# A change to a kernel

A Trainium2 kernel in raw Bass. Each change is traced through the code before it is run; then its result is given, and at the end why.

## The inputs

From the reference program:

~~~python
D_MODEL = 1024
BATCH = 1
SEQ = 256
DEPTH = 1
N_HEADS_ATTN = 8
HEAD_DIM = 64
ATTN_WIDTH = N_HEADS_ATTN * HEAD_DIM
IDX_HEADS = 8
IDX_DIM = 32
TOPK_MAX = 256
Q_BLOCK = 128
CONV_WIDTH = D_MODEL - ATTN_WIDTH
CONV_GROUPS = 8
CONV_K = 3
MIX_WIDTH = ATTN_WIDTH + CONV_WIDTH
ROPE_THETA = 500000.0
ROPE_DIM = HEAD_DIM // 4
D_FF = ((-(-8 * D_MODEL // 3)) + 255) // 256 * 256
DEEPNORM_ALPHA = (2.0 * DEPTH) ** 0.25
DEEPNORM_BETA = (8.0 * DEPTH) ** -0.25
EPS = 1e-5
NEG_INF = -1e30
IN_SPLITS = (ATTN_WIDTH, HEAD_DIM, HEAD_DIM, IDX_HEADS * IDX_DIM, IDX_DIM, IDX_HEADS,
             CONV_WIDTH, CONV_WIDTH, CONV_WIDTH)
IN_COLS = sum(IN_SPLITS)
DEPTH_2 = 2
N_MIXERS = 4
N_PER_MIXER = tuple((DEPTH_2 - m + N_MIXERS - 1) // N_MIXERS for m in range(N_MIXERS))
PLE_DIM = 256
ROPE_THETA_2 = 10000.0
EPS_2 = 1e-6
D_FF_2 = (-((-8 * D_MODEL) // 3) + 255) // 256 * 256
GLA_HEADS = 4
GLA_DK = D_MODEL // 2
GLA_DV = D_MODEL
GLA_HK = GLA_DK // GLA_HEADS
def setup_inputs(seed=0):
    out = dict(first_inputs(seed))
    for name, value in second_inputs(seed + 1).items():
        if name != "x":
            out[name + "_2"] = value
    return out
def setup_inputs(seed=0):
    import zlib
    import numpy as np
    out = dict(_drawn_inputs(seed))
    spreads = {}
    factors = {'ple_norm_2': 5.684,
     'gla_b_gate_f_2': 8.0,
     'gla_b_gate_b_2': 8.0,
     'diff_g_q_2': 3.644,
     'diff_g_k_2': 3.703,
     'diff_lam_q1_2': 2.864,
     'diff_lam_k1_2': 5.567,
     'diff_lam_k2_2': 6.176,
     'diff_g_sub_2': 2.796}
    for name, (base, spread) in spreads.items():
        noise = np.random.default_rng([zlib.crc32(name.encode()), seed]).standard_normal(out[name].shape)
        drawn = base * np.exp(spread * noise) if base else spread * noise
        out[name] = jnp.asarray(drawn.astype(out[name].dtype))
    for name, factor in factors.items():
        out[name] = (out[name] * factor).astype(out[name].dtype)
    return out
~~~

## The kernel

This version passes the check below. Parts that the changes do not touch are left out, as marked.

~~~python
from contextlib import ExitStack
import numpy as np
import concourse.bass as bass
from concourse import mybir
F32 = mybir.dt.float32
F32R = mybir.dt.float32r
ALU = mybir.AluOpType
ACT = mybir.ActivationFunctionType
AX = mybir.AxisListType.X
P = 128
T = 256
D = 1024
KT = D // P
# ... lines 14 to 16 left out
HD = 64
NH = 8
IH, ID = 8, 32
# ... lines 20 to 28 left out
SLAB = 4096
QW = 512
C_K, C_GB = 512, 936
KV = 424
K_V, QI_A, QI_B, KI_WI = (0, 128), (128, 256), (256, 384), (384, 424)
# ... lines 34 to 39 left out
def column_of(rows):
    at, n = {}, 0
    for name, k in rows:
        at[name] = n
        n += k
# ... lines 45 to 53 stand in the diff
        out[:, COL_C[name]:COL_C[name] + a.shape[1]] = a
    p = np.arange(P)
    put("ident", np.eye(P))
    put("blk", (p[:, None] // HD == p[None, :] // HD) * 1.0)
    pos = np.arange(T, dtype=np.float32)
    for tag, width, half, theta in (("q", HD, 8, 500000.0), ("i", ID, 8, 500000.0), ("d", HD, 32, 10000.0)):
        rot = np.zeros((P, P))
        cos, sin = np.ones((P, T)), np.zeros((P, T))
        inv = (theta ** (-(np.arange(half) * 2.0) / (2 * half))).astype(np.float32)
        ang = (pos[None, :] * inv[:, None]).astype(np.float32).astype(np.float64)
        for m in range(P):
            d = m % width
            if d < 2 * half:
                rot[m + half if d < half else m - half, m] = -1.0 if d < half else 1.0
                cos[m], sin[m] = np.cos(ang[d % half]), np.sin(ang[d % half])
        put("rot_" + tag, rot)
        put("cos_" + tag, cos)
        put("sin_" + tag, sin)
    tri = np.where(p[None, :] <= p[:, None], 0.0, NEG)
    put("causal", np.concatenate([tri, np.zeros((P, P)), tri], 1))
# ... lines 74 to 79 stand in the diff
    def __init__(self, name, n, cols, tiles, dmas, by="split", loop=False, ahead=True, ring=True,
                 slot=None):
        self.name, self.n, self.cols, self.tiles, self.dmas = name, n, cols, tiles, dmas
        self.by, self.split, self.loop, self.ahead, self.ring = by, by == "split", loop, ahead, ring
        self.slot = slot
def plan():
    ffn = lambda k: [Phase(f"gate_up{k}", FT // 2, SLAB, 4, 2, loop=True), Phase(f"down{k}", KT, F, 1, 2, loop=True)]
    ple = lambda k: [Phase(f"ple_proj{k}", 1, 2048, 8, 1), Phase(f"ple_gate{k}", 2, SLAB, 4, 1)]
    ada = lambda i: Phase(f"ada{i}", 1, SLAB, 0, 1, by="mod", ahead=False, ring=i < 2, slot=i % 2)
# ... lines 89 to 96 stand in the diff
        Phase("out1", 2, SLAB, 4, 1), *ffn(1), *ple(1),
        Phase("diff_q", 2, SLAB, 4, 1), Phase("diff_k", 2, SLAB, 4, 1), Phase("diff_v", 2, SLAB, 2, 1),
        Phase("out2", 2, SLAB, 4, 1), *ffn(2), *ple(2),
    ]
    slabs = []
    used = {"split": 0, "mod": 0, "direct": 0, "kv": 0, "pe": 0}
    tile = 0
    slot_dmas, last = [0, 0], [None, None]
    for ph in phases:
        ph.s0, ph.j0, ph.tile0, ph.used0 = len(slabs), used["split"] // 4, tile, used[ph.by]
        if ph.slot is None:
            ph.slot = 1 - slot
        ph.landed, ph.free = [], []
# ... lines 110 to 113 left out
                used["direct"] = tile
# ... lines 115 to 121 left out
    for n, ph in enumerate(phases):
        ph.next = next((q for q in phases[n + 1:] if q.split), None) if ph.ahead else None
    return phases
PHASES = plan()
PH = {ph.name: ph for ph in PHASES}
class At:
    def __init__(self, i, it=None, b=None):
        self.i, self.it, self.b = i, it, b
# ... lines 130 to 152 left out
class Steps:
    def __init__(self, eng, own):
        self.eng, self.own, self.n = eng, own, {}
    def seen(self, sem, k=1):
        self.n[sem.name] = self.n.get(sem.name, 0) + k
    def next(self, sem, k=1):
        self.seen(sem, k)
        self.eng.wait_ge(sem, self.n[sem.name])
    def again(self, sem=None, less=0):
        sem = sem or self.own
        wait(self.eng, sem, self.n.get(sem.name, 0) - less)
    def did(self, ins, sem=None):
        sem = sem or self.own
        self.seen(sem)
        ins.then_inc(sem, 1)
    def link(self, ins, sem=None):
        self.did(ins, sem)
        self.again(sem)
class Banks:
    def __init__(self, pe):
        self.pe, self.n, self.last = pe, {}, {}
    def settle(self, b):
        if b.name in self.last:
            self.pe.wait_ge(*self.last[b.name])
    def claim(self, b, sem):
        self.settle(b)
        self.n[sem.name] = self.n.get(sem.name, 0) + 1
        self.last[b.name] = (sem, self.n[sem.name])
        return self.n[sem.name]
    def skip(self, b, sem, total):
        self.n[sem.name] = max(self.n.get(sem.name, 0), total)
        self.last[b.name] = (sem, total)
def build(nc, a, out):
    ctx = ExitStack()
    with ctx:
# ... lines 188 to 191 left out
        place = {}
        def sb(name, words, dt=F32, at=None):
            o = taken[0] if at is None else at
            if at is None:
                taken[0] += (words + 7) // 8 * 8
            assert o + words <= ARENA, (name, o + words)
            place[name] = o
            return nc.alloc_sbuf_tensor_at(name, [P, words], dt, offset=BASE + 4 * o)
        raw = [sb(f"raw{i}", SLAB) for i in range(2)]
        whi = [sb(f"whi{i}", SLAB, F32R) for i in range(2)]
        wlo = [sb(f"wlo{i}", SLAB, F32R) for i in range(2)]
        const = sb("const", NC)
        ones = sb("ones", P)
        cols_a, cols_b = sb("cols_a", NA), sb("cols_b", NB)
        mod = sb("mod", 48)
        fold = sb("fold", 48)
        c_act = sb("c_act", 8)
# ... lines 209 to 219 left out
        om = sb("om", KT * T)
# ... lines 221 to 224 left out
        rstd = sb("rstd", T + 2)
        work = sb("work", 2048)
        acthi, actlo = sb("acthi", FT * T, F32R), sb("actlo", FT * T, F32R)
        U = place["acthi"]
# ... lines 229 to 234 stand in the diff
        early = [sb(f"early{i}", SLAB, at=U + 1408 + SLAB * i) for i in range(2)]
        sq, pp = sb("sq", 2048, at=U), sb("pp", 2048, at=U + 4096)
        ln_sq = sb("ln_sq", 2048, at=place["work"])
        rope_in, rope_out = sb("rope_in", 2048, at=U), sb("rope_out", 2048, at=U + 2048)
# ... lines 239 to 277 left out
        G = [ctx.enter_context(nc.psum_tensor(f"gemm{i}", [P, 512], F32)) for i in range(4)]
        X = [ctx.enter_context(nc.psum_tensor(f"aux{i}", [P, 512], F32)) for i in range(4)]
        def sem(name):
            return ctx.enter_context(nc.semaphore(name))
        landed = [sem("landed0"), sem("landed1")]
        part_in, part_used = [sem(f"part_in{i}") for i in range(10)], sem("part_used")
        lam_landed, kv_done, p_trans, p_read = sem("lam_landed"), sem("kv_done"), sem("p_trans"), sem("p_read")
        sq_added = sem("sq_added")
        res_in, mod_set = sem("res_in"), sem("mod_set")
        c_in, res_scaled, sums_ready = sem("c_in"), sem("res_scaled"), sem("sums_ready")
# ... lines 288 to 293 stand in the diff
        tile_done = sem("tile_done")
        dve_read = sem("dve_read")
        act_step, dve_step, pool_step = sem("act_step"), sem("dve_step"), sem("pool_step")
        setup_t, c_ready_t, c_ready, p_in = sem("setup_t"), sem("c_ready_t"), sem("c_ready"), sem("p_in")
        lam_sum, lam_exp = sem("lam_sum"), sem("lam_exp")
        om_ready, ohi_ready, olo_ready = sem("om_ready"), sem("ohi_ready"), sem("olo_ready")
# ... lines 300 to 306 left out
        rope_src, rope_cos, rot_done, rot_read, roped = (
            sem("rope_src"), sem("rope_cos"), sem("rot_done"), sem("rot_read"), sem("roped"))
        v_src, gc_ready, idx_done, relu_done, idx_acc = (
            sem("v_src"), sem("gc_ready"), sem("idx_done"), sem("relu_done"), sem("idx_acc"))
        mixed_ready, mod_done, mod_read = sem("mixed_ready"), sem("mod_done"), sem("mod_read")
# ... lines 312 to 334 left out
        def A(name, t=0, n=1):
            return cols_a[:, COL_A[name] + t:COL_A[name] + t + n]
        def B(name, t=0, n=1):
            return cols_b[:, COL_B[name] + t:COL_B[name] + t + n]
        def tl(buf, t, n=1, w=T):
            if isinstance(t, int):
                return buf[:, t * w:(t + n) * w]
            return buf[:, bass.ds(t * w, n * w)]
# ... lines 343 to 345 left out
        def v3(ap, n):
            return ap.rearrange("p (r n) -> p r n", r=n)
        ident = C("ident")
        MOD_SUM = {**{i: macc0[i] for i in range(4)}, 4: acc_a, 5: acc_b, 6: acc_a, 7: acc_b, 8: acc_c, 9: acc_b,
# ... lines 350 to 353 left out
        def kmaj(w, c0, n, i=0):
            v = w.rearrange("(k p) n -> p k n", p=P)
            return v[:, :, c0 + i * n:c0 + (i + 1) * n] if isinstance(i, int) else v[:, :, bass.ds(i * n + c0, n)]
        def flat(slot, k, n):
            buf = raw[slot] if isinstance(slot, int) else slot
            return buf[:, 0:k * n].rearrange("p (k n) -> p k n", k=k)
        w_in, ada = a["w_in"][0], a["w_ada"][0]
        gla_in, diff_in = a["gla_w_in_2"][0], a["diff_w_in_2"][0]
        def columns(w, c0):
            return lambda i, slot: [(flat(slot, KT, 512), kmaj(w, c0, 512, i))]
        def gate_up(wg, cg, wu, cu):
            def srcs(i, slot):
                v = raw[slot][:, :].rearrange("p (k g n) -> p k g n", k=KT, g=2)
                return [(v[:, :, 0, :], kmaj(wg, cg, 256, i)), (v[:, :, 1, :], kmaj(wu, cu, 256, i))]
            return srcs
        def down(w):
            def srcs(i, slot):
# ... lines 371 to 380 stand in the diff
        def ada_part(n):
            k = 2 * (n % PARTS)
            return (part[part_of(n)[0]][:, :].rearrange("p (k n) -> p k n", k=2),
                    kmaj(ada, 512 * PART_SLABS[n // PARTS], 512)[:, k:k + 2, :])
        def z_slab(i, slot):
# ... lines 386 to 393 stand in the diff
            "gla_z": z_slab,
            "gla_q": columns(gla_in, 0), "gla_k": columns(gla_in, 512), "gla_v": columns(gla_in, 1024),
            "gla_r": columns(gla_in, 2048), "out1": columns(a["gla_w_out_2"][0], 0),
            "diff_q": columns(diff_in, 0), "diff_k": columns(diff_in, 1024), "diff_v": columns(diff_in, 2048),
            "out2": columns(a["diff_w_out_2"][0], 0),
# ... lines 399 to 411 left out
        def quarters(ph, t):
            early = {1: (4,), 2: (2, 2), 4: (2, 2, 0, 0), 8: (4,) + 7 * (0,)}
# ... lines 414 to 425 left out
        def _(sp):
            sp.dma_start(rows_c[0:KT, :], a["c"][0].rearrange("(r n) -> r n", n=P)).then_inc(c_in, 16)
            sp.dma_start(ident, a["shape_constants"][:, 0:P]).then_inc(c_in, 16)
            def load_part(n):
                if part_of(n)[1]:
                    sp.wait_ge(part_used, n - (7 if n < 16 else 1))
                dst, src = ada_part(n)
# ... lines 433 to 454 stand in the diff
                    if ph.free[0 if at.it is not None else at.i] is not None:
                        by = {f[0] for f in (ph.free[1:] if at.it is not None else [ph.free[at.i]])}
                        assert len(by) == 1
                        done = reader_done[by.pop()]
                        sp.wait_ge(done, at.of([f[1] if f else 0 for f in ph.free]))
                    for dst, src in sources[ph.name](at.i, slot):
                        sp.dma_start(dst, src).then_inc(landed[slot], 16)
                    for more in behind.get((ph.name, at.i), ()) if at.it is None else ():
# ... lines 463 to 469 left out
            for n in range(4):
                sp.wait_ge(out_read, n + 1)
                if n == 3:
                    sp.wait_ge(last_read, 1)
                sp.dma_start(rows_out[:, :, 256 * n:256 * (n + 1)],
                             v3(o_tok[:, :], 2)[:, :, 256 * n:256 * (n + 1)]).then_inc(stored, 16)
            sp.wait_ge(stored, 64)
        @block.gpsimd
        def _(pool):
# ... lines 479 to 482 left out
            def key_cosines():
                pool.wait_ge(const_in, 16)
                pool.wait_ge(rope_src, 2)
                pool.tensor_tensor(tl(rope_out, 7)[0:ID, :], tl(rope_in, 7)[0:ID, :], C("cos_i", T)[0:ID, :], ALU.mult)
                me.did(pool.tensor_tensor(tl(rope_out, 4)[0:HD, :], tl(rope_in, 4)[0:HD, :], C("cos_q", T)[0:HD, :],
                                          ALU.mult), rope_cos)
            def query_cosines(src, t, cos):
                pool.wait_ge(rope_src, src)
# ... lines 491 to 526 left out
            def add_square(m, a0, slots, parity, n=None):
                wait(pool, sq_added, m + a0)
                src = tl(slots, parity)
                if isinstance(m, int) and m == 0:
                    pool.tensor_copy(sq_sum[:, :], src).then_inc(sq_added, 1)
                else:
                    last = isinstance(m, int) and m == KT - 1
                    pool.tensor_tensor(sq_sum[:, :], sq_sum[:, :], src, ALU.add).then_inc(
# ... lines 535 to 562 left out
            def layer_sums(name):
                n = me.n.get(ln_sq_ready.name, 0)
                for t in range(1, KT - 1):
                    pool.wait_ge(dve_read, FIRST_RES[name] + t + 1)
# ... lines 567 to 574 left out
            pool.wait_ge(tile_done, PH["down0"].tile0)
# ... lines 576 to 602 left out
                me.did(pool.tensor_tensor(v3(d_t1[:, :], 2), v3(tl(buf, t, 2), 2), bc(C("cos_d", T), 2),
                                          ALU.mult), qk_cos)
# ... lines 605 to 610 left out
        def _(act):
# ... lines 612 to 629 left out
            def split(ph, at, q):
                slot, w = (ph.slot + at.parity) % 2, ph.cols // 4
                hslot = (ph.j0 + at.parity) % 2
                if q == 0:
                    act.wait_ge(landed[slot], at.of(ph.landed))
                act.activation(whi[hslot][:, q * w:(q + 1) * w], raw[slot][:, q * w:(q + 1) * w],
                               ACT.Copy).then_inc(hi_ready, 1)
            def ahead(ph, at, q):
# ... lines 638 to 643 left out
            def high_and_square(m, o, a0, src, hi, slots, parity):
                wait(act, om_ready, m + (o + 1))
                act.activation(tl(hi, m), src, ACT.Copy).then_inc(ohi_ready, 1)
                wait(act, sq_added, m + (a0 - 1))
                act.activation(tl(slots, parity), tl(res, m), ACT.Square).then_inc(sq_ready, 1)
            def next_seen():
                for sem_ in (om_ready, ohi_ready, sq_ready):
# ... lines 651 to 666 left out
            def roots(pairs, scale, e, done=stat_done, ready=sd_ready):
# ... lines 668 to 671 left out
                for bank, dst in pairs:
                    me.did(act.activation(dst, dst, ACT.Exp, scale=-0.5), ready)
            def squares(groups, src, buf):
                for g in groups:
                    me.next(mixed_ready, 2)
                    me.did(act.activation(tl(buf, 2 * g, 2), tl(src, 2 * g, 2), ACT.Square), sq_ready)
            def group_root(groups, src, buf, scale, e, banks, then=None):
                squares(groups, src, buf)
                if then:
# ... lines 681 to 689 stand in the diff
                def after(at, t, tiles):
                    m = at.lin(t, tiles)
                    wait(act, dve_read, m + (freed + 1))
                    act.activation(tl(ln_sq, m), tl(res, m), ACT.Square, scale=D ** -0.5).then_inc(ln_sq_ready, 1)
# ... lines 694 to 712 left out
            def split_all(name, free=None, qs=range(4)):
                if free:
                    wait(act, tile_done, PH[free].tile0 + 4)
                for q in qs:
                    split(PH[name], At(0), q)
            def take(name, t, dst, ready):
                wait(act, tile_done, PH[name].tile0 + t + 1)
# ... lines 720 to 728 left out
            for n, (bank, dst) in enumerate(((G[0][:, 0:T], tl(rope_in, 4)), (G[1][0:40, 0:T], tl(rope_in, 7)[0:40, :]),
                                             (G[2][:, 0:T], tl(rope_in, 5)), (G[3][:, 0:T], tl(rope_in, 6)))):
                act.wait_ge(kv_done, n + 1)
# ... lines 732 to 735 left out
            me.did(act.activation(v3(vtok[:, :], 2)[:, :, HD:72], tok[:, :, HD:72], ACT.Copy,
                                  scale=IH ** -0.5 * ID ** -0.5), v_src)
# ... lines 738 to 758 left out
            def group_squares(g, ready, n):
                act.wait_ge(ready, n)
# ... lines 761 to 775 left out
            def beside_head(i):
                if i in (5, 6):
                    act.wait_ge(part_used, 12)
# ... lines 779 to 810 left out
            def layer_norm(n, squares):
# ... lines 812 to 816 left out
                wait(act, tile_done, PH["out0" if n == 0 else "down0"].tile0 + 8)
# ... lines 818 to 826 left out
                for t in range(KT + 1):
                    if t < KT:
                        me.did(act.activation(tl(res, t), tl(res, t), ACT.Identity, bias=b[:, t:t + 1],
                                              scale=g[:, t:t + 1]), res_ready)
# ... lines 831 to 833 left out
            def ffn(k):
# ... lines 835 to 852 left out
                early = lambda at, t: high_and_square(at.i, o, a0, tl(om, at.i), ohi, dsq, at.parity)
# ... lines 854 to 894 left out
            for h in range(GH + 1):
# ... lines 896 to 898 left out
                if h == 0:
                    wait(act, tile_done, PH["gla_r"].tile0 + 8)
# ... lines 901 to 906 left out
            def ple(k):
# ... lines 908 to 918 left out
                early = k == 1
# ... lines 920 to 977 left out
        def _(dve):
# ... lines 979 to 1005 left out
            def prep(make, order=range(KT), free=None, hi=ohi, lo=olo):
                if free:
                    wait(dve, tile_done, free)
                def rest(t):
                    me.next(ohi_ready)
                    me.did(low_part(t, tl(om, t), hi, lo), olo_ready)
                last = None
                for t in order:
                    me.did(make(t), om_ready)
                    if last is not None:
                        rest(last)
                    last = t
                rest(last)
# ... lines 1019 to 1025 stand in the diff
                        dve.wait_ge(early_in[i - 2][k // 4], 16)
                    w, c = src[:, 512 * k:512 * (k + 1)], c_act[:, k:k + 1]
                    if k == 0:
# ... lines 1029 to 1035 stand in the diff
                i, part_ = PART_SLABS[n // PARTS], n % PARTS
                acc = MOD_SUM[i][:, :]
                buf = part[part_of(n)[0]]
                dve.wait_ge(part_in[part_of(n)[0]], 16 * (part_of(n)[1] + 1))
                if part_ == 0:
                    wait(dve, mod_done, sum_free(i))
                for j in range(2):
                    k = 2 * part_ + j
                    w, c = buf[:, 512 * j:512 * (j + 1)], c_act[:, k:k + 1]
                    if k == 0:
                        me.link(dve.tensor_scalar(acc, w, c, None, ALU.mult))
                    else:
                        me.link(dve.scalar_tensor_tensor(acc, w, c, acc, ALU.mult, ALU.add),
                                part_used if j else None)
            dve.wait_ge(set_zero, 3)
            dve.wait_ge(c_ready, 1)
            modulate(0)
            modulate(1)
# ... lines 1054 to 1065 stand in the diff
                modulate_part(n)
            dve.wait_ge(lam_landed, 64)
            lam4 = lam_in[:, :].rearrange("p (e s n) -> p e s n", e=2, s=2)
            me.link(dve.tensor_tensor(lam4[:, :, 0, :], lam4[:, :, 0, :], lam4[:, :, 1, :], ALU.mult))
            me.did(dve.tensor_reduce(lam[:, 0:2], lam4[:, :, 0, :], AX, ALU.add), lam_sum)
            def rope_keys():
                me.next(rot_done)
                parts = ((4, slice(0, HD), 0, "sin_q"), (7, slice(0, ID), T, "sin_i"))
                for t, rows, c0, sin in parts:
# ... lines 1075 to 1107 left out
            def short_conv(t):
                wait(dve, tile_done, PH["in_hc"].tile0 + t + 1)
                bank = G[t]
                u = upad[:, (T + 2) * t:(T + 2) * (t + 1)]
                me.next(gc_ready)
                me.link(dve.tensor_tensor(u[:, 2:T + 2], bank[:, 0:T], tl(gc, t), ALU.mult), dve_read)
                me.link(dve.tensor_scalar(tl(conv, t), u[:, 0:T], A("conv_w", t), None, ALU.mult))
                for j in (1, 2):
# ... lines 1116 to 1121 stand in the diff
                    me.did(dve.max(top8[:, 8 * tt:8 * tt + 8], kept[:, c0:c0 + n]))
                for tt, c0, n in BLOCKS:
                    me.again(less=1)
                    me.did(dve.match_replace(kept[:, c0:c0 + n], top8[:, 8 * tt:8 * tt + 8], kept[:, c0:c0 + n],
                                             TAKEN))
                me.again()
            me.link(dve.tensor_scalar(allow[:, :], kept[:, :], TAKEN / 1e3, NEG, ALU.is_gt, ALU.mult))
            me.did(dve.tensor_tensor(allow[:, :], allow[:, :], C("causal", 384), ALU.add))
            rope_queries(0, X[1], "sin_q")
            rope_queries(2, X[2], "sin_q")
            def gated_conv(t):
                wait(dve, tile_done, PH["in_gb"].tile0 + t + 1)
# ... lines 1134 to 1191 left out
            dve.wait_ge(mod_done, 9)
            me.link(dve.tensor_tensor(mod[:, 16:24], X[3][:, 16:24], A("b_ada", 16, 8), ALU.add), mod_read)
# ... lines 1194 to 1199 left out
            def residual(tiles, gate=None):
                def one(at, t, bank):
# ... lines 1202 to 1207 left out
                    ins.then_inc(dve_read, 1)
# ... lines 1209 to 1212 left out
            def second_fold():
                dve.wait_ge(mod_done, 10)
                me.link(dve.tensor_tensor(mod[:, 24:40], X[3][:, 24:40], A("b_ada", 24, 16), ALU.add), mod_read)
# ... lines 1216 to 1227 left out
            def layer_norm(n):
# ... lines 1229 to 1234 left out
                def scale(t):
# ... lines 1236 to 1248 left out
                wait(dve, tile_done, PH["out0" if n == 0 else "down0"].tile0 + 8)
# ... lines 1250 to 1264 left out
            def out_gemm(name, row):
# ... lines 1266 to 1269 left out
                def after(at, t):
                    m = 4 * at.i + t
                    dve.wait_ge(dve_read, d + m + 1)
# ... lines 1273 to 1279 left out
            def ffn(k):
                n0 = FT * k
                def one(at, t, bank):
# ... lines 1283 to 1285 left out
                    dst = tl(gt if t % 2 == 0 else ut, j)
# ... lines 1287 to 1295 left out
                if k == 0:
                    dve.wait_ge(mod_done, 12)
                    me.link(dve.tensor_tensor(mod[:, 40:48], X[3][:, 40:48], A("b_ada", 40, 8), ALU.add), mod_read)
                    dve.wait_ge(res_ready, KT)
                d, h = me.n.get(dve_read.name, 0), me.n.get(ohi_ready.name, 0)
                def early(at, t):
# ... lines 1302 to 1304 left out
                    dve.wait_ge(dve_read, at.lin(d + 1, 1))
                    dve.tensor_scalar(tl(om, m), tl(res, m), gain, None, ALU.mult).then_inc(om_ready, 1)
                    dve.wait_ge(ohi_ready, at.lin(h + 1, 1))
                    dve.tensor_tensor(tl(olo, m), tl(om, m), tl(ohi, m).bitcast(F32), ALU.subtract).then_inc(olo_ready, 1)
# ... lines 1309 to 1317 left out
                if k:
                    for sem_ in (om_ready, ohi_ready, olo_ready):
                        me.seen(sem_, KT)
            def ple(k):
# ... lines 1322 to 1326 left out
                def add(t):
# ... lines 1328 to 1370 left out
            for t in range(4):
                wait(dve, tile_done, PH["gla_q"].tile0 + t + 1)
# ... lines 1373 to 1417 left out
                me.link(dve.tensor_tensor(v3(g_m[:, :], 2), v3(G[0][:, :], 2), bc(C("gla_mask", 2 * P), 2),
                                          ALU.mult), gs_read)
# ... lines 1420 to 1460 left out
                me.did(dve.tensor_tensor(v3(d_t2[:, :], 2), v3(X[2 + r % 2][:, :], 2), bc(C("sin_d", T), 2), ALU.mult),
                       qk_rot_read)
# ... lines 1463 to 1511 left out
            dve.tensor_copy(v3(o_tok[:, :], 2)[:, :, D - P:D], v3(G[0][:, :], 2)[:, :, 0:P]).then_inc(last_read, 1)
        @block.tensor
        def _(pe):
# ... lines 1515 to 1525 left out
            def gemm(name, freed, shape="plain", olo_from=None, order=range(KT), after=None, before=None,
# ... lines 1527 to 1529 left out
                def body(at):
# ... lines 1531 to 1536 left out
                    for t in range(ph.tiles):
                        bank, n = bank_of(ph, at, t)
                        if shape == "gate_up":
                            by = gate_in if t % 2 == 0 else up_in
                            if first:
                                banks.claim(bank, by)
                            else:
                                wait(pe, by, at.lin(FT * int(name[-1]) + t // 2 - 1, 2))
# ... lines 1545 to 1556 left out
                        for n_, k in enumerate(ks):
# ... lines 1558 to 1564 left out
                            else:
                                src = {"down": (acthi, actlo), "ple": (p_hi, p_lo)}.get(shape, operand)
# ... lines 1567 to 1590 left out
            def group_stats(groups, mat, buf, ready_banks):
                for n, g in enumerate(groups):
                    bank = ready_banks[n % len(ready_banks)]
                    banks.claim(bank, sd_ready)
                    me.next(sq_ready)
                    pe.matmul(bank[:, :], mat, tl(buf, 2 * g, 2), start=True, stop=True).then_inc(stat_done, 1)
            def keep_warm(bank, n, moving=None):
                moving = const[:, 0:512] if moving is None else moving
# ... lines 1599 to 1631 stand in the diff
                for k in range(2):
                    for tt in range(TT):
# ... lines 1634 to 1653 stand in the diff
            banks.last[X[1].name] = (rot_read, 2)
            pe.wait_ge(rope_src, 2)
            pe.matmul(X[1][0:HD, 0:T], C("rot_q")[0:HD, 0:HD], tl(rope_in, 4)[0:HD, :], start=True, stop=True)
            pe.matmul(X[1][0:ID, T:2 * T], C("rot_i")[0:ID, 0:ID], tl(rope_in, 7)[0:ID, :], start=True,
                      stop=True).then_inc(rot_done, 1)
            banks.claim(X[0], v_src)
            banks.n[v_src.name] += 1
            banks.last[X[0].name] = (v_src, 2)
            for tt in range(TT):
                pe.transpose(X[0][:, 72 * tt:72 * tt + HD], tl(rope_in, 4)[HD:P, tt * P:(tt + 1) * P], ident[HD:P, HD:P])
                ins = pe.transpose(X[0][:, 72 * tt + HD:72 * tt + 72], tl(rope_in, 7)[ID:ID + IH, tt * P:(tt + 1) * P],
                                   ident[ID:ID + IH, ID:ID + IH])
            ins.then_inc(vt_done, 1)
            def rotate(src, bank, mat, t):
                banks.claim(bank, rot_read)
                pe.wait_ge(rope_src, src)
                pe.matmul(bank[:, :], C(mat), tl(rope_in, t, 2), start=True, stop=True).then_inc(rot_done, 1)
            rotate(4, X[2], "rot_i", 5)
# ... lines 1672 to 1680 stand in the diff
                    ins.then_inc(tile_done, 1)
                    return
                if t == 0:
                    pe.wait_ge(lo_ready, 4 * (ph.j0 + 1))
                hi, lo = (slab_view(ph, b[ph.j0 % 2], "plain") for b in (whi, wlo))
                banks.claim(G[t], freed)
# ... lines 1687 to 1727 left out
            def values(h):
# ... lines 1729 to 1734 left out
                pe.matmul(X[2][rows, P:T], vtok[:, 72:72 + HD], pt[:, T:T + P], start=False, stop=True,
                          skip_group_check=True).then_inc(pv_done, 1)
# ... lines 1737 to 1765 left out
            def layer_norm():
                pe.wait_ge(dve_read, STREAM[0] + KT)
                pe.matmul(X[0][:, 0:T], ones[:, :], tl(res, KT - 1), start=False, stop=True)
                me.next(ln_sq_ready, KT)
                pe.matmul(X[1][:, 0:T], ones[:, :], tl(ln_sq, KT - 1), start=False, stop=True).then_inc(mean_done, 1)
            OPERANDS = [0]
            STREAM = [banks.n[dve_read.name]]
            def out_columns(i, ts, ks, first, last):
                ph = PH["out0"]
                hi, lo = (slab_view(ph, b[(ph.j0 + i) % 2], "plain") for b in (whi, wlo))
                for t in ts:
                    if first:
                        banks.claim(G[t], dve_read)
                    for n, k in enumerate(ks):
                        if t == 0 and i == 0:
                            pe.wait_ge(olo_ready, OUT_ORDER.index(k) + 1)
# ... lines 1782 to 1786 left out
            pe.wait_ge(lo_ready, 4 * (PH["out0"].j0 + 1))
# ... lines 1788 to 1791 left out
            pe.wait_ge(lo_ready, 4 * (PH["out0"].j0 + 2))
# ... lines 1793 to 1836 left out
            pe.wait_ge(landed[slot], ph.landed[0])
# ... lines 1838 to 1861 left out
            def outputs(h):
# ... lines 1863 to 1866 left out
                for e in range(2):
                    for tt in range(TT):
                        v = g_v[:, tt * D + h * GDV + e * P:tt * D + h * GDV + e * P + P]
                        pe.matmul(bank[:, e * T + tt * P:e * T + (tt + 1) * P], v,
                                  tl(g_st, h % 2)[:, tt * P:(tt + 1) * P], start=first, stop=False,
                                  skip_group_check=True)
# ... lines 1873 to 1926 left out
            def block_sums(r):
                banks.claim(X[r % 2], qk_sd)
                me.next(qk_sq)
                pe.matmul(X[r % 2][:, :], C("blk"), tl(d_sq, r % 2, w=512), start=True, stop=True).then_inc(qk_stat, 1)
            def partners(r):
                banks.claim(X[2 + r % 2], qk_rot_read)
                pe.wait_ge(qk_normed, r + 1)
                src = tl(d_q, 2 * r, 2) if r < 4 else tl(d_k, 2 * r - 8, 2)
                pe.matmul(X[2 + r % 2][:, :], C("rot_d"), src, start=True, stop=True).then_inc(qk_rot, 1)
# ... lines 1936 to 1992 left out
            for m in range(KT):
                bank, c0 = (X[(m // 2 + 1) % 4], (m % 2) * P) if m < KT - 1 else (G[0], 0)
# ... lines 1995 to 2016 left out
~~~

## The check

Each version is built for the chip and then run in the instruction-level simulator with its race detector on. The run must end, and the outputs must be finite and agree with the reference within bounds. A version can fail by a data race, a semaphore race, a deadlock, NaN or inf, wrong values, a read of memory that it has not written, or a refusal by the build. The simulator fills memory that was never written with NaN and refuses most reads of bytes that still belong to an earlier tile.

## Change 1, to the kernel above

~~~diff
--- before.py
+++ after.py
@@ -45,9 +45,10 @@
     return at, n
 COL_A, NA = column_of(ROWS_A)
 COL_B, NB = column_of(ROWS_B)
-CONSTS = [("ident", P), ("blk", P), ("rot_q", P), ("rot_i", P), ("rot_d", P), ("cos_q", T), ("sin_q", T),
-          ("cos_i", T), ("sin_i", T), ("cos_d", T), ("sin_d", T), ("causal", 3 * P), ("gla_mask", 2 * P)]
+CONSTS = [("ident", P), ("rot_q", P), ("rot_i", P), ("cos_q", T), ("sin_q", T), ("cos_i", T), ("sin_i", T),
+          ("blk", P), ("causal", 3 * P), ("rot_d", P), ("cos_d", T), ("sin_d", T), ("gla_mask", 2 * P)]
 COL_C, NC = column_of(CONSTS)
+FIRST_C = COL_C["blk"]
 def shape_constants():
     out = np.zeros((P, NC), np.float32)
     def put(name, a):
@@ -74,6 +75,7 @@
     same = p[:, None] // CH == p[None, :] // CH
     put("gla_mask", np.concatenate([same & (p[:, None] <= p[None, :]), same & (p[:, None] > p[None, :])], 1) * 1.0)
     return out
+ADA_ORDER = (0, 2, 1, 3)
 PART_SLABS = tuple(range(4, 12))
 PARTS = 4
 class Phase:
@@ -89,8 +91,8 @@
     direct = lambda name, slot: Phase(name, 1, SLAB, 4, 1, by="direct", ahead=False, slot=slot)
     phases = [
         ada(0), ada(1), ada(2), ada(3),
-        Phase("in_kv", 1, 8 * KV, 0, 1, by="kv", ahead=False, slot=0),
-        direct("in_q", 1), direct("in_gc", 0), direct("in_hc", 1), direct("in_gb", 0),
+        Phase("in_kv", 1, 8 * KV, 0, 1, by="kv", ahead=False, ring=False, slot=0),
+        Phase("in_q", 1, SLAB, 4, 1, by="direct", ahead=False, ring=False, slot=1), direct("in_gc", 0), direct("in_hc", 1), direct("in_gb", 0),
         Phase("out0", 2, SLAB, 4, 1, slot=1), *ffn(0),
         Phase("gla_z", 1, 8 * 3 * RANK, 0, 2, by="pe"), Phase("gla_q", 1, SLAB, 4, 1),
         Phase("gla_k", 1, SLAB, 4, 1), Phase("gla_v", 2, SLAB, 2, 1), Phase("gla_r", 2, SLAB, 4, 1),
@@ -229,6 +231,7 @@
         xin, pin = sb("xin", 2048, at=place["work"]), sb("pin", 1024, at=place["ohi"])
         part = [sb(f"part{4 * i + q}", 1024, at=place[w] + 1024 * q) for i, w in enumerate(("whi1", "wlo1")) for q in range(4)]
         part += [sb(f"part{8 + i}", 1024, at=place["p_hi"] + 1024 * i) for i in range(2)]
+        kv_w, q_w = sb("kv_w", 8 * KV, at=place["whi0"]), sb("q_w", SLAB, at=place["wlo0"])
         macc0 = [sb(f"macc{i}", 512, at=place["om"] + 512 * i) for i in range(4)]
         acc_a, acc_b, acc_c = sb("acc_a", 512, at=place["mean"]), sb("acc_b", 512, at=place["wgate"]), sb("acc_c", 512, at=U + 10248)
         rows_a, rows_b, rows_c = (sb(f"rows_{n}", P, at=U + 1024 + P * i) for i, n in enumerate("abc"))
@@ -288,6 +291,7 @@
         early_in = [[sem(f"early_in{i}{h}") for h in range(2)] for i in range(2)]
         params_in, gates_in, const_in, x_in = sem("params_in"), sem("gates_in"), sem("const_in"), sem("x_in")
         set_zero = sem("set_zero")
+        kv_in, q_in, late_const_in = [sem("kv_in0"), sem("kv_in1")], sem("q_in"), sem("late_const_in")
         hi_ready, lo_ready = sem("hi_ready"), sem("lo_ready")
         dve_summed = sem("dve_summed")
         z_done = sem("z_done")
@@ -371,10 +375,10 @@
                 v, s, h = flat(slot, FT, P), kmaj(w, 0, P, i), FT // 2
                 return [(v[:, 0:h, :], s[:, 0:h, :]), (v[:, h:FT, :], s[:, h:FT, :])]
             return srcs
-        def kv_slab(i, slot):
-            return [(flat(slot, KT, KV), kmaj(w_in, C_K, KV))]
+        def kv_half(h):
+            return flat(kv_w, KT, KV)[:, 4 * h:4 * h + 4, :], kmaj(w_in, C_K, KV)[:, 4 * h:4 * h + 4, :]
         def ada_halves(n, slot):
-            v, s = flat(slot, KT, 512), kmaj(ada, 512 * n, 512)
+            v, s = flat(slot, KT, 512), kmaj(ada, 512 * ADA_ORDER[n], 512)
             return [(v[:, 0:4, :], s[:, 0:4, :]), (v[:, 4:KT, :], s[:, 4:KT, :])]
         def part_of(n):
             return (n % 8, n // 8) if n < 16 else (8 + n % 2, (n - 16) // 2)
@@ -386,8 +390,7 @@
             v = flat(slot, KT, 48)
             return [(v[:, :, 0:32], kmaj(gla_in, 3072, 32)), (v[:, :, 32:48], kmaj(gla_in, 3088, 16))]
         sources = {
-            **{f"ada{i}": columns(ada, 512 * i) for i in range(2)},
-            "in_q": columns(w_in, 0), "in_kv": kv_slab,
+            **{f"ada{i}": columns(ada, 512 * ADA_ORDER[i]) for i in range(2)},
             "in_gc": columns(w_in, C_GC), "in_hc": columns(w_in, C_HC), "in_gb": columns(w_in, C_GB),
             "out0": columns(a["w_out"][0], 0),
             "gate_up0": gate_up(a["w_gate"][0], 0, a["w_up"][0], 0), "down0": down(a["w_down"][0]),
@@ -433,22 +436,28 @@
                 sp.dma_start(dst, src).then_inc(part_in[part_of(n)[0]], 16)
             def load_x():
                 sp.dma_start(v3(xin[:, :], 2), a["x"][0].rearrange("(t p) n -> p t n", p=P)).then_inc(x_in, 16)
-            def load_const():
-                sp.dma_start(const[:, P:NC], a["shape_constants"][:, P:NC]).then_inc(const_in, 16)
+            def load_const(c0, c1, ready):
+                sp.dma_start(const[:, c0:c1], a["shape_constants"][:, c0:c1]).then_inc(ready, 16)
+            def load_kv(h):
+                sp.dma_start(*kv_half(h)).then_inc(kv_in[h], 16)
+            def load_ada(n):
+                for half, (dst, src) in enumerate(ada_halves(n, early[n - 2])):
+                    sp.dma_start(dst, src).then_inc(early_in[n - 2][half], 16)
+            def load_q():
+                sp.dma_start(flat(q_w, KT, 512), kmaj(w_in, 0, 512)).then_inc(q_in, 16)
             def load_gates():
                 sp.wait_ge(mod_done, 12)
                 sp.dma_start(wgate[0:RANK, :], a["gla_w_gate_f_2"][0]).then_inc(gates_in, 16)
                 sp.dma_start(wgate[32:32 + RANK, :], a["gla_w_gate_b_2"][0]).then_inc(gates_in, 16)
             parts = lambda *ns: [lambda n=n: load_part(n) for n in ns]
-            behind = {("ada1", 0): [load_x], ("in_q", 0): [*parts(0, 1), load_const, *parts(2, 3, 4, 5)],
-                      ("in_gc", 0): parts(6, 7), ("in_hc", 0): parts(*range(8, 16)), ("in_gb", 0): parts(16, 17),
+            behind = {("ada1", 0): [load_x, lambda: load_kv(0), lambda: load_ada(2), lambda: load_ada(3),
+                                    lambda: load_kv(1), *parts(0, 1, 2, 3), load_q, lambda: load_const(P, FIRST_C, const_in),
+                                    *parts(4, 5), lambda: load_const(FIRST_C, NC, late_const_in), *parts(6, 7)],
+                      ("in_hc", 0): parts(*range(8, 18)),
                       ("out0", 0): parts(*range(18, 24)), ("gate_up0", 0): parts(24, 25),
                       **{("gate_up0", i): parts(23 + i) for i in range(3, 9)}, ("gla_z", 0): [load_gates]}
             for ph in PHASES:
                 if not ph.ring:
-                    i = int(ph.name[3:]) - 2
-                    for half, (dst, src) in enumerate(ada_halves(i + 2, early[i])):
-                        sp.dma_start(dst, src).then_inc(early_in[i][half], 16)
                     continue
                 def load(at, ph=ph):
                     slot = (ph.slot + at.parity) % 2
@@ -681,9 +690,10 @@
                     then()
                 roots([(banks[n], tl(buf, 2 * g, 2)) for n, g in enumerate(groups)], scale, e)
             act.wait_ge(set_zero, 3)
-            act.wait_ge(mod_set, 1)
             me.again(res_in)
             for t in range(KT):
+                if t % 4 == 0:
+                    act.wait_ge(mod_set, t // 4 + 1)
                 me.did(act.activation(tl(om, t), tl(res, t), ACT.Identity, bias=mod[:, t:t + 1],
                                       scale=mod[:, 8 + t:9 + t]), om_ready)
             def tile_square(freed):
@@ -1019,7 +1029,8 @@
             def modulate(i):
                 src = raw[PH[f"ada{i}"].slot] if i < 2 else early[i - 2]
                 acc = macc0[i][:, :]
-                for k in range(KT - 2):
+                last = KT - 3 if i < 2 else KT - 1
+                for k in range(last + 1):
                     if i < 2 and k == 0:
                         dve.wait_ge(landed[i], 16)
                     if i >= 2 and k % 4 == 0:
@@ -1029,7 +1040,7 @@
                         ins = dve.tensor_scalar(acc, w, c, None, ALU.mult)
                     else:
                         ins = dve.scalar_tensor_tensor(acc, w, c, acc, ALU.mult, ALU.add)
-                    if k < KT - 3:
+                    if k < last:
                         me.link(ins)
                 me.did(ins, dve_summed)
             def modulate_part(n):
@@ -1054,12 +1065,17 @@
             me.next(setup_t)
             me.did(dve.tensor_copy(cols_b[:, :], G[0][:, P:P + NB]))
             me.did(dve.tensor_copy(cols_a[:, :], G[0][:, 0:NA]), dve_read)
+            def first_modulation(h):
+                dve.wait_ge(mod_done, 2 * h + 2)
+                me.again(dve_read)
+                mine = lambda ap: v3(ap, 2)[:, :, 4 * h:4 * h + 4]
+                me.link(dve.tensor_tensor(mine(mod[:, 0:16]), mine(X[3][:, 0:16]), mine(A("b_ada", 0, 16)), ALU.add), mod_read)
+                scale = mod[:, 8 + 4 * h:12 + 4 * h]
+                me.did(dve.tensor_scalar(scale, scale, 1.0, None, ALU.add), mod_set)
+            first_modulation(0)
             modulate(2)
             modulate(3)
-            dve.wait_ge(mod_done, 4)
-            me.again(dve_read)
-            me.link(dve.tensor_tensor(mod[:, 0:16], X[3][:, 0:16], A("b_ada", 0, 16), ALU.add), mod_read)
-            me.did(dve.tensor_scalar(mod[:, 8:16], mod[:, 8:16], 1.0, None, ALU.add), mod_set)
+            first_modulation(1)
             me.seen(om_ready, KT)
             me.did(dve.memset(v3(upad[:, :], 4)[:, :, 0:2], 0.0))
             for n in range(6):
@@ -1116,6 +1132,7 @@
                     me.link(dve.scalar_tensor_tensor(tl(conv, t), u[:, j:j + T], A("conv_w", 4 * j + t), tl(conv, t),
                                                      ALU.mult, ALU.add))
             me.again(idx_acc)
+            dve.wait_ge(late_const_in, 16)
             me.link(dve.tensor_tensor(kept[:, :], score[:, :], C("causal", 384), ALU.add))
             for _ in range(TOPK // 8):
                 for tt, c0, n in BLOCKS:
@@ -1599,33 +1616,37 @@
                 banks.settle(bank)
                 for _ in range(n):
                     pe.matmul(bank[:, 0:moving.shape[1]], ones[:, :], moving, start=True, stop=True)
+            def column_sums(i, acc, start=True):
+                for m in range(4):
+                    ins = pe.matmul(X[3][:, 4 * i + m:4 * i + m + 1], acc[:, P * m:P * (m + 1)], ones[:, 0:1],
+                                    start=start, stop=True, skip_group_check=True)
+                ins.then_inc(mod_done, 1)
             def modulation(i):
-                if i < 4:
-                    src = raw[i] if i < 2 else early[i - 2]
-                    pe.wait_ge(landed[i] if i < 2 else early_in[i - 2][1], 16)
-                    for k in (KT - 2, KT - 1):
-                        for m in range(4):
-                            pe.matmul(X[3][:, 4 * i + m:4 * i + m + 1], src[:, 512 * k + P * m:512 * k + P * (m + 1)],
-                                      c_act[:, k:k + 1], start=k == KT - 2 and m == 0, stop=False, skip_group_check=True)
-                    pe.wait_ge(dve_summed, i + 1)
-                else:
-                    pe.wait_ge(part_used, PARTS * (PART_SLABS.index(i) + 1))
-                for m in range(4):
-                    ins = pe.matmul(X[3][:, 4 * i + m:4 * i + m + 1], MOD_SUM[i][:, P * m:P * (m + 1)], ones[:, 0:1],
-                                    start=i >= 4, stop=True, skip_group_check=True)
-                ins.then_inc(mod_done, 1)
+                pe.wait_ge(part_used, PARTS * (PART_SLABS.index(i) + 1))
+                column_sums(i, MOD_SUM[i])
+            def last_columns(n):
+                src, i = raw[n], ADA_ORDER[n]
+                pe.wait_ge(landed[n], 16)
+                for k in (KT - 2, KT - 1):
+                    for m in range(4):
+                        pe.matmul(X[3][:, 4 * i + m:4 * i + m + 1], src[:, 512 * k + P * m:512 * k + P * (m + 1)],
+                                  c_act[:, k:k + 1], start=k == KT - 2 and m == 0, stop=False, skip_group_check=True)
+            def first_sums_of(n):
+                pe.wait_ge(dve_summed, n + 1)
+                column_sums(ADA_ORDER[n], macc0[n], start=n >= 2)
             pe.wait_ge(c_in, 32)
             banks.claim(X[3], c_ready)
             pe.transpose(X[3][:, 48:56], rows_c[0:KT, :], ident[0:KT, 0:KT]).then_inc(c_ready_t, 1)
             pe.wait_ge(set_zero, 3)
             pe.wait_ge(c_ready, 1)
             banks.claim(X[3], mod_read)
-            modulation(0)
+            last_columns(0)
+            first_sums_of(0)
             pe.wait_ge(params_in, 16 * (len(ROWS_A) + len(ROWS_B)))
             banks.claim(G[0], dve_read)
             pe.transpose(G[0][:, 0:NA], rows_a[0:NA, :], ident[0:NA, 0:NA])
             pe.transpose(G[0][:, P:P + NB], rows_b[0:NB, :], ident[0:NB, 0:NB]).then_inc(setup_t, 1)
-            modulation(1)
+            last_columns(1)
             pe.wait_ge(x_in, 16)
             for n, bank in enumerate((X[0], X[1], X[2], G[1])):
                 banks.claim(bank, res_in)
@@ -1634,20 +1655,24 @@
                         ins = pe.transpose(bank[:, k * T + tt * P:k * T + (tt + 1) * P],
                                            tl(xin, tt, w=D)[:, (2 * n + k) * P:(2 * n + k + 1) * P], ident)
                 ins.then_inc(setup_t, 1)
-            modulation(2)
-            modulation(3)
-            keep_warm(G[2], 4, ones[:, :])
-            ph = PH["in_kv"]
-            w = flat(ph.slot, KT, KV)
-            pe.wait_ge(landed[ph.slot], ph.landed[0])
-            for k in range(KT):
-                pe.wait_ge(om_ready, k + 1)
-                for bank, (c0, c1) in zip(G, (K_V, KI_WI, QI_A, QI_B)):
-                    if k == 0:
-                        banks.claim(bank, rope_src)
-                    ins = pe.matmul(bank[0:c1 - c0, 0:T], w[:, k, c0:c1], tl(om, k), start=k == 0, stop=k == KT - 1)
-                    if k == KT - 1:
-                        ins.then_inc(kv_done, 1)
+            first_sums_of(1)
+            def keys_and_values(half):
+                w = flat(kv_w, KT, KV)
+                pe.wait_ge(kv_in[half], 16)
+                for k in range(4 * half, 4 * half + 4):
+                    pe.wait_ge(om_ready, k + 1)
+                    for bank, (c0, c1) in zip(G, (K_V, KI_WI, QI_A, QI_B)):
+                        if k == 0:
+                            banks.claim(bank, rope_src)
+                        ins = pe.matmul(bank[0:c1 - c0, 0:T], w[:, k, c0:c1], tl(om, k), start=k == 0, stop=k == KT - 1)
+                        if k == KT - 1:
+                            ins.then_inc(kv_done, 1)
+            keys_and_values(0)
+            banks.claim(X[3], mod_read)
+            first_sums_of(2)
+            keep_warm(X[2], 2, ones[:, :])
+            first_sums_of(3)
+            keys_and_values(1)
             pe.wait_ge(const_in, 16)
             banks.claim(X[1], rot_read)
             banks.n[rot_read.name] += 1
@@ -1672,9 +1697,11 @@
             def projection(name, t, freed):
                 ph = PH[name]
                 if not ph.split:
-                    if t == 0:
+                    if t == 0 and ph.ring:
                         pe.wait_ge(landed[ph.slot], ph.landed[0])
-                    w = flat(ph.slot, KT, 512)
+                    elif t == 0:
+                        pe.wait_ge(q_in, 16)
+                    w = flat(ph.slot if ph.ring else q_w, KT, 512)
                     banks.claim(G[t], freed)
                     for k in range(KT):
                         ins = pe.matmul(G[t][:, 0:T], w[:, k, t * P:(t + 1) * P], tl(om, k), start=k == 0, stop=k == KT - 1)
~~~

### Trace

1. Hunks in order.
 - CONSTS is reordered, FIRST_C = column of "blk"; ident stays first.
 - ADA_ORDER (0,2,1,3) is added.
 - in_kv and in_q become ring=False.
 - kv_w (8*424 = 3392 words) goes at whi0, q_w (4096 words) at wlo0.
 - New semaphores: kv_in0, kv_in1, q_in, late_const_in.
 - kv_slab becomes kv_half, ada_halves uses ADA_ORDER, and sources drop in_q and in_kv.
 - The SP order moves into `behind[("ada1", 0)]`; non-ring phases just `continue`.
 - ACT waits mod_set per half.
 - modulate runs all eight k for n >= 2.
 - DVE splits the first modulation into halves; a late_const_in wait precedes causal.
 - PE gets column_sums, last_columns, first_sums_of, keys_and_values; projection reads q_w.

2. Constant columns. ident 0..128, rot_q 128..256, rot_i 256..384, cos_q 384..640, sin_q ..896, cos_i ..1152, sin_i ..1408, blk at 1408, causal 1536..1920, rot_d, cos_d, sin_d, gla_mask. The first load covers 128..1408, the late one 1408..NC. `pool.wait_ge(const_in, 16)` guards cos_i and cos_q, and PE's `pe.wait_ge(const_in, 16)` guards rot_q and rot_i; all lie in the early part. causal has its wait on DVE.
 Does anything read blk before the late load lands, without a wait? blk is used by group_stats in the attention part, after top-k probably, or possibly for q/k norm; those lines are partly left out. keep_warm's default moving operand is `const[:, 0:512]`, columns 0..512, all early: ident, rot_q, rot_i and half of cos_q. PE already waited const_in before later warmups; the one before it passes ones. The DVE's late wait precedes top-k, and `allow` derives from it. rot_d, cos_d and gla_mask come much later through chains on DVE. A blk read on PE takes squares of mixed output, and mixed depends on attention, which depends on allow. gated_conv squares could use blk earlier, but in DVE program order gated_conv stands after the late_const_in wait, and PE's group_stats waits sq_ready from ACT, which waits gated_ready. That closes it where printed.

3. Does kv_w at whi0 collide with parts? part 0..3 sit at whi1 and 4..7 at wlo1, 8..9 at p_hi. whi0 and wlo0 are free of those. Who first writes whi0? ACT's split of out0 or its successor, at hslot = ph.j0 % 2. used["split"] starts at zero, so out0 slab 0 has j0 = 0 and hslot 0: whi0 is written. When? By then in_kv and in_q must have been read by PE. `split_all(name, free=None, qs)` has `wait(act, tile_done, PH[free].tile0 + 4)` when free is given; the calls are left out. If out0 slab 0 lands early (out0 slot 1 follows in_hc in slot 1), `act.wait_ge(landed[slot], at.of(ph.landed))` waits for out0's slab, and SP loads that only after in_hc's readers are done through ph.free. PE computes in_hc after in_q and kv, so landing of out0 implies in_hc tile_done, hence q_w and kv_w reads are complete in PE order. wlo0 is written by a later low part after hi_ready, so it is covered by the same chain. Does DVE or Pool touch whi0 or wlo0 sooner under aliases? Lines 209 to 277 are partly left out; no printed alias does.

4. Ring bookkeeping with ring=False. In plan, lines 110 to 113 and 115 to 121 are left out; ring=False previously covered ada2 and ada3, with by="mod". Now in_kv (by "kv") and in_q (by "direct") skip the ring. Whether `landed`/`free` counting tests ph.ring and whether used["direct"]/tile advance still happen is in unseen lines. ph.landed counts slot_dmas: ada0 slot 0, ada1 slot 1, then in_gc slot 0 and in_hc slot 1. If the plan guards with ph.ring, in_gc.landed is 32 on landed0 and in_hc is 32 on landed1, matching the two loads each. `ring` was added for exactly such loads.
 What frees slot 0 for in_gc? Last user of slot 0 is then ada0, by "mod". `done = reader_done[by.pop()]`: before the change in_q's slot 1 followed ada1 and in_kv's slot 0 followed ada0, both by "mod", so reader_done has "mod". The value: f[1] for "mod" from used["mod"], which would be count i+1 in phase order: ada0 is 1, ada1 is 2.

5. What does reader_done["mod"] count, and does it still mean the raw slab is read? Presumably mod_done. PE increments mod_done in order: first_sums_of(0) gives 1, first_sums_of(1) gives 2, (2) gives 3, (3) gives 4. raw[0] holds load 0, and the first increment follows last_columns(0) and dve_summed 1, after which DVE and PE have both finished raw[0]. raw[1]: last_columns(1) is earlier on PE and dve_summed >= 2 precedes the second increment. So in_gc behind mod_done 1 and in_hc behind 2 are safe, and each column_sums completes after earlier PE matmuls.

6. SP queue deadlock test. SP issues ada0, ada1, then load_x, kv half 0, ada2, ada3, kv half 1, parts 0..3, q, const, parts 4, 5, late const, parts 6, 7 with no waits (part_of(n)[1] is 0 for n < 8). Then in_gc waits mod_done 1. in_hc waits mod_done 2, then parts 8..17. load_part(8) waits part_used 1, up to load_part(15) 8; load_part(16) and 17 have part_of (8,0), (9,0), so no wait. in_gb, slot 0, then waits for in_gc readers (tile_done). Does DVE need something behind in_gb to free parts? Parts 0..7 are loaded already; DVE issues `for n in range(6)` parts then goes on to ropes. Parts 8..15 need part_used n-7: part 13 needs 6, part 14 needs 7, part 15 needs 8. Part_used 7 and 8 come from DVE modulate_part(6) and (7), somewhere after n in range(6). Previously parts 8..15 likewise stood behind in_hc, before in_gb, so that dependency stayed. Parts 16, 17 moved ahead of in_gb. p_hi+... their space is at p_hi: is it touched early by something else? Part 16 before was issued after in_gb's load, which waits in_gc tiles done; now without that. Which tile overlays p_hi early? Its first later use is PLE; p is read via pin at ohi and p_trans. No printed early alias of p_hi shows; lines left out might, and no guess is made.

7. Early buffers: early[0] is at U+1408, 4096 words, early[1] at U+5504 up to U+9600. rows_* sit at U+1024..1408, acc_c at U+10248. Unchanged placement. xin is at work and is unchanged.
 Does early[0] get overwritten by something issued before modulate reads it? rope_in at U..U+2048 and rope_out at U+2048..4096 overlap early[0]. ACT writes rope_in after kv_done, which follows keys_and_values(1), which follows first_sums_of(3), which waits dve_summed 4. DVE reads of early are complete then. PE no longer reads early. Pool writes follow rope_src. Closed by `pe.wait_ge(dve_summed, n + 1)`.

8. DVE modulate. i < 2: last = 5, k = 0..5, as earlier. i >= 2: last = 7; `if i >= 2 and k % 4 == 0` waits early_in[i-2][k//4], k=4 gives half 1, semaphores filled to 16 by load_ada. Then `me.link(ins)` for k < last and `me.did(ins, dve_summed)`. me.link waits dve_step each time. Good. dve_summed reaches 4.
 The om overlap: macc0..3 sit at om+0..2047, om being 8*256 = 2048 words! macc_i occupies om tiles 2i and 2i+1. ACT now writes om tiles 0..3 after mod_set >= 1, meaning om words 0..1023 = macc0 and macc1. macc0[0], macc0[1] were consumed by column sums with mod_done 2 before mod_set 1, so those are free. `modulate(2)` writes macc2 = om tiles 4, 5 and macc3 = tiles 6, 7; ACT writes tiles 4.. only after mod_set 2, after mod_done 4. So ADA_ORDER and the half split line up exactly. MOD_SUM maps i to macc0[i], but first_sums_of uses macc0[n]; parts handle i >= 4 only.

9. Column mapping: load n carries ada slab ADA_ORDER[n]: n=0 slab 0 (mod cols 0..3), n=1 slab 2 (cols 8..11), n=2 slab 1 (4..7), n=3 slab 3 (12..15). first_modulation(0): `v3(ap, 2)[:, :, 0:4]` of 0:16 is columns 0..3 and 8..11; scale is mod[8:12]. Half 1 gives 4..7, 12..15, scale 12:16. Right. ACT uses mod t and 8+t for t = 0..3 after mod_set 1.

10. PSUM bank X[3]: last_columns(0) starts with start=True, which clears the bits of X[3] over the bank and writes column 0; columns 1..3 overwrite since bits are clear; the second k adds. first_sums_of(0) has start=False (n >= 2 false) and adds. last_columns(1), i=2: start=True at column 8 clears the bits of all the bank; columns 0..3 are complete and data stays. Good: slab 0 sums came earlier in PE order. n=2: start=True for each m, single matmul each, clear and overwrite. Fine, as nothing accumulates across.
 X[3] conflicts: banks.claim(X[3], mod_read) number 1 waits the earlier c_ready. DVE reads X[3] cols after mod_done 2. PE's next write is first_sums_of(2) after the second `banks.claim(X[3], mod_read)`, which settles on mod_read 1, incremented by the DVE add. Then count becomes 2, matching the second first_modulation's mod_read. The next claim of X[3] waits 2, and later mod_reads continue to count via the claims. Previously one claim and one mod_read happened here; now two of each, so relative counts hold unless a literal exists: `pe.wait_ge(mod_read...)` literals are not printed. Are other mod_read waits absolute? Not shown.

11. PE transposes between: G[0] params, X[0], X[1], X[2], G[1] for x. The keys claims cover `zip(G, ...)`: G[0] waits dve_read 1, G[1] waits res_in 4, and G[2], G[3] are first used. keep_warm moved from G[2] to X[2], with `banks.settle(X[2])` waiting res_in 3; it leaves banks.last unchanged. Later rotate(4, X[2]) claims X[2] and is PE-ordered. G[2] could not be used, since it holds an open group; X[2] is closed data. ACT or DVE read X[2] for res only, settled. Good.

12. keys_and_values(0) accumulates k=0..3 into G banks, interrupted by X writes, then k=4..7 with start False. Each bank has one group, so bits survive. `pe.wait_ge(om_ready, k + 1)` with ACT did order: om_ready 1..4 after mod_set 1. Does ACT's wait depend on mod_set 2 and hence on PE first_sums_of(3), which precedes keys_and_values(1)? Yes, and it precedes the k=4 wait: no cycle. keys_and_values(0) needs om 4, needing mod_set 1, DVE first_modulation(0) after mod_done 2: PE issued both before. DVE's modulate(2) follows. No cycle. DVE needs setup_t before (cols copies `me.next(setup_t)`): the params transpose precedes. Does `me.next(setup_t)` wait absolute 1 while x transposes add more? Unchanged.
 A in first_modulation: `me.again(dve_read)` waits dve_read 1 for cols_a. Second call likewise 1 still. cols_a is written last before modulate, fine. Half 0's scale op has no DVE wait on its own mod_set before half 1, but they touch different mod columns. The 3D operands: v3 with r=2, each sliced 4; one PSUM input; legal.

13. DVE order against the old one: `me.again(dve_read)` needs dve_read 1 issued by DVE itself. mod_set is incremented by did after link waits mod_read of the add. me.link(..., mod_read) waits self.n[mod_read] = 1, then 2. PE does not add to it. Good. mod_set 1 then 2: ACT's literal t//4+1. Any Pool wait on mod_set? Not printed.

14. ACT's om writes race with PE reading macc? Tile 0..3 covered in step 8. DVE's later parts use MOD_SUM 4 onward at acc_a etc. acc_a is at mean, acc_b at wgate, acc_c at U+10248: unchanged. Part loads earlier than before: parts 0..7 now issue at once into whi1 and wlo1, unused at that time. early, xin and c rows are unaffected.

15. q_w: in projection, `ph.slot if ph.ring else q_w` and flat accepts a buffer by isinstance. q_in waited at t == 0. kv_w reads whi0, which is F32 allocated over an F32R tensor, as part does. The matmul pair F32 × F32 stays. kv_half: destination `[:, 4h:4h+4, :]` of shape [128,4,424] matches source. SBUF growth is none, since at= is given.
 in_gc's slot 0 now waits only on mod; its landed count rests on unseen plan lines. in_kv.free lookups are skipped by `continue`. Lines 110s: if `ph.ring` governs the counting, as its name and ada2/ada3 imply, tile0 for in_q stays. A counting that excluded the tile advance for ring=False would shift tile_done waits; that is unseen. For ada2 and ada3, "mod" did have to reach 4 if used counts later, which is not decisive.

16. Weighing. No printed line breaks order, bounds or values. The residual risks are the plan's treatment of a non-ring "direct" phase, and unseen aliases of whi0, wlo0 and p_hi. The riskiest new access is ACT overwriting om tiles 0..3 while macc2 and macc3 are still live, closed by `act.wait_ge(mod_set, t // 4 + 1)`. The forecast is a pass.

Verdict before the run: it passes the check (chance of passing: 77 in 100).

### Result

The version passed the check. It also gave the right result on a Trainium2 chip.

## Why change 1 passed

A near version failed with a semaphore race:

~~~text
SemaphoreRace: Pool (I-598) waits for semaphore $129 const_in >= 16, which can be met by SP (I-188) (incremented it to 16) and also by SP (I-191) (incremented it to 32): on hardware the wait may pass after either.
~~~

From that version to this one (the hunks that bear on the fault; 2 others are left out):

~~~diff
--- before.py
+++ after.py
@@ -292,5 +292,5 @@
         params_in, gates_in, const_in, x_in = sem("params_in"), sem("gates_in"), sem("const_in"), sem("x_in")
         set_zero = sem("set_zero")
-        kv_in, q_in = [sem("kv_in0"), sem("kv_in1")], sem("q_in")
+        kv_in, q_in, late_const_in = [sem("kv_in0"), sem("kv_in1")], sem("q_in"), sem("late_const_in")
         hi_ready, lo_ready = sem("hi_ready"), sem("lo_ready")
         dve_summed = sem("dve_summed")
@@ -437,6 +437,6 @@
             def load_x():
                 sp.dma_start(v3(xin[:, :], 2), a["x"][0].rearrange("(t p) n -> p t n", p=P)).then_inc(x_in, 16)
-            def load_const(c0, c1):
-                sp.dma_start(const[:, c0:c1], a["shape_constants"][:, c0:c1]).then_inc(const_in, 16)
+            def load_const(c0, c1, ready):
+                sp.dma_start(const[:, c0:c1], a["shape_constants"][:, c0:c1]).then_inc(ready, 16)
             def load_kv(h):
                 sp.dma_start(*kv_half(h)).then_inc(kv_in[h], 16)
@@ -452,6 +452,6 @@
             parts = lambda *ns: [lambda n=n: load_part(n) for n in ns]
             behind = {("ada1", 0): [load_x, lambda: load_kv(0), lambda: load_ada(2), lambda: load_ada(3),
-                                    lambda: load_kv(1), *parts(0, 1, 2, 3), load_q, lambda: load_const(P, FIRST_C),
-                                    *parts(4, 5), lambda: load_const(FIRST_C, NC), *parts(6, 7)],
+                                    lambda: load_kv(1), *parts(0, 1, 2, 3), load_q, lambda: load_const(P, FIRST_C, const_in),
+                                    *parts(4, 5), lambda: load_const(FIRST_C, NC, late_const_in), *parts(6, 7)],
                       ("in_hc", 0): parts(*range(8, 18)),
                       ("out0", 0): parts(*range(18, 24)), ("gate_up0", 0): parts(24, 25),
@@ -1133,5 +1133,5 @@
                                                      ALU.mult, ALU.add))
             me.again(idx_acc)
-            dve.wait_ge(const_in, 32)
+            dve.wait_ge(late_const_in, 16)
             me.link(dve.tensor_tensor(kept[:, :], score[:, :], C("causal", 384), ALU.add))
             for _ in range(TOPK // 8):
~~~

The constants after `ident` now arrive in two DMAs, so a wait on one shared count was the easiest thing to break. In the passing version each DMA has its own semaphore: `load_const(P, FIRST_C, const_in)` and `load_const(FIRST_C, NC, late_const_in)`. Then `pool.wait_ge(const_in, 16)` and PE's `pe.wait_ge(const_in, 16)` can be met by one load only, and `dve.wait_ge(late_const_in, 16)` guards `causal`.

The near version put both loads on `const_in`. Its message names that: Pool I-598 waits for `const_in >= 16`, which SP I-188 meets by raising it to 16 and SP I-191 meets too, to 32. The rule is in the message, and the Trainium skill's DMA page gives the hardware reason: each load adds 16 through up to 16 engines that finish separately, so with two in flight a count of 16 can mix increments of both before the first has landed. Pool could then read `cos_i` or `cos_q` too early.

The other risky place, ACT overwriting `om` tiles 0 to 3, is kept by `act.wait_ge(mod_set, t // 4 + 1)`: `mod_set` 1 follows `mod_done` 2, when `macc0[0]` and `macc0[1]` have been summed.

The trace in hindsight. Steps 2 and 8 decided it: step 2 matched the early and late column ranges to their waits, and step 8 closed the `om` overlap. Step 2 never asked whether one semaphore could have served both loads.



Steps 3, 4, 5, 6 and 15 leaned on left-out lines: the plan's counting, `reader_done`, and aliases of `whi0`, `wlo0` and `p_hi`. Step 2's account of `blk` rested partly on them too. The pass shows no fault there under the simulator, and the chip run gave the right result.

To carry over. When one DMA is split into two that can be in flight together, check that each wait names a semaphore which only the load or loads it counts can raise to the awaited count.
